# A change to a kernel

A Trainium2 kernel in raw Bass. Each change is traced through the code before it is run; then its result is given, and at the end why.

## The inputs

From the reference program:

~~~python
D_MODEL = 1024
BATCH = 1
SEQ = 512
DEPTH = 2
DEC_BATCH = 8
DEC_SEQ = 1
PAST_LEN = 4096
PAGE_SIZE = 128
D_MIX = 2 * D_MODEL
CONV_WIDTH = 4
CHUNK = 64
NORM_EPS = 1e-6
SSD_WIDTH = D_MIX // 2
SSD_HEAD_DIM = 64
SSD_HEADS = SSD_WIDTH // SSD_HEAD_DIM
SSD_GROUPS = 2
SSD_HPG = SSD_HEADS // SSD_GROUPS
SSD_STATE = 128
SSD_CONV_DIM = SSD_WIDTH + 2 * SSD_GROUPS * SSD_STATE
RET_WIDTH = D_MIX // 4
RET_HEADS = 4
RET_HEAD_DIM = RET_WIDTH // RET_HEADS
ROPE_BASE = 10000.0
LRU_WIDTH = D_MIX // 4
LRU_BLOCKS = 8
LRU_BLOCK_DIM = LRU_WIDTH // LRU_BLOCKS
LRU_C = 8.0
IN_WIDTH = SSD_WIDTH + SSD_CONV_DIM + SSD_HEADS + 4 * RET_WIDTH + 2 * LRU_WIDTH
PEER_KEYS = 128
PEER_EXPERTS = PEER_KEYS * PEER_KEYS
PEER_HEADS = 8
PEER_TOPK = 16
PEER_QUERY_DIM = 256
PEER_HALF = PEER_QUERY_DIM // 2
PEER_TOKEN_BLOCK = 256
kernel_name = 'hymba_ssd_retnet_rglru_peer_step'
~~~

The reference program's inputs, by name, type and shape:

~~~text
x_prompt: float32 [1, 512, 1024]
x_sample: float32 [8, 1, 1024]
state_ssd: float32 [2, 8, 16, 128, 64]
state_ssd_conv: float32 [2, 8, 3, 1536]
state_ret: float32 [2, 8, 4, 128, 128]
state_lru: float32 [2, 8, 512]
state_lru_conv: float32 [2, 8, 3, 512]
norm1_w: float32 [2, 1024]
w_in: float32 [2, 1024, 5648]
ssd_conv_w: float32 [2, 4, 1536]
ssd_conv_b: float32 [2, 1536]
ssd_dt_bias: float32 [2, 16]
ssd_a_log: float32 [2, 16]
ssd_d: float32 [2, 16]
ssd_norm_w: float32 [2, 1024]
lru_conv_w: float32 [2, 4, 512]
lru_conv_b: float32 [2, 512]
lru_wa: float32 [2, 8, 64, 64]
lru_ba: float32 [2, 512]
lru_wi: float32 [2, 8, 64, 64]
lru_bi: float32 [2, 512]
lru_lambda: float32 [2, 512]
w_out: float32 [2, 2048, 1024]
norm2_w: float32 [2, 1024]
peer_wq: float32 [2, 1024, 2048]
peer_keys: float32 [2, 8, 2, 128, 128]
peer_u: float32 [2, 16384, 1024]
peer_v: float32 [2, 16384, 1024]
final_norm_w: float32 [1024]
~~~

## The kernel

This version passes the check below. Parts that the changes do not touch are left out, as marked.

~~~python
from contextlib import ExitStack
import numpy as np
import concourse.bass as bass
from concourse import mybir
F32 = mybir.dt.float32
U32 = mybir.dt.uint32
ACT = mybir.ActivationFunctionType
ALU = mybir.AluOpType
AX = mybir.AxisListType
DEPTH, D, SEQ, NS = 2, 1024, 512, 8
T = SEQ + NS
HALF = T // 2
PAST = 4096
EPS = 1e-6
KT = D // 128
H_SSD, P_SSD, N_SSD = 16, 64, 128
H_RET, D_RET = 4, 128
KEYS, H_PEER, TOPK = 128, 8, 16
HC = 2 * H_PEER
SLOTS = H_PEER * TOPK
CH = 128
NCH = SEQ // CH
XBC, XR, KV, Q, Z, G, GATE = 0, 12, 16, 24, 28, 36, 40
NT = 44
Y_SSD, Y_RET, MIX = 16, 24, 28
UNITS = NT + 16 + 16
RING = 4
TILES_L = 1 + NT + 8 + 16
GRP, NG = 1, KEYS
NB, BT, EARLY = 6, 44, 1
TG = 4
NTG = KEYS // TG
TT = 128
SIDE, DENSE = 392, 264
QUADS = BT // 4
NQ = NB * QUADS
AB = 8
BLOCKS = [(0, 128)] + [(256 + 88 * i, 88) for i in range(3)] + [(128, 128)]
NBLK, ND = len(BLOCKS), 3
STEPS = 73
PIECES = (NBLK - 1) * STEPS
PAIRS, NROW = 5, 10
LAG = 6
SG = 4
NSG = SLOTS // SG
EXPERTS = KEYS * KEYS
TURN_IN, TURN_SAMPLE, TURN_CHUNK, TURN_OUT, TURN_QUERY = 52, 8, 8, 26, 34
TURN_ONE = TURN_SAMPLE + TURN_CHUNK
ONE_AT, LATE_AT = TURN_IN, TURN_IN + TURN_ONE
def pieces_due(s):
    if s < 65:
        return min(PIECES, -(-9 * (s + 1) // 2))
    return min(PIECES + NQ, PIECES + 3 * (s - 64) // 2)
def tile_of(s):
    if s < 65:
        return int(7 + 1.06 * s)
    if s < 109:
        return int(76 + 0.75 * (s - 65))
    return int(109 + 0.484 * (s - 109))
def tile_of_piece(p):
    return tile_of(2 * p / 9)
EXP_AT = {6: 0} | {tile_of_piece((m - 1) * STEPS + 62) + 1: m for m in range(1, NBLK)}
TURN_AT = {tile_of_piece(m * STEPS) + 3: m for m in range(1, ND + 1)}
GELU_AT = {g: tile_of(2 * g + 1) + 3 for g in range(SLOTS // 2)}
QUADS_FROM = 80
def quads_after(i):
    return range(max(i - QUADS_FROM, 0) * 2, min(max(i + 1 - QUADS_FROM, 0) * 2, NQ))
ROWS_AT = 1
def sums_due(n):
    return NSG if n == NTG - 1 else 0 if n <= ROWS_AT else int((n - 1) * 1.07)
def pair_uses(b):
    return (SLOTS + PAIRS - 1 - b // 2) // PAIRS
def row_uses(b):
    return pair_uses(b) + (SLOTS + NROW - 1 - b) // NROW
C_N1, C_N2, C_CW, C_CB, C_D, C_NW, C_BA, C_BI, C_LAM, NCOL = 0, 8, 16, 80, 96, 104, 112, 116, 120, 124
K_COS, K_SIN, K_PERM, K_ID, K_MASK, K_DM, K_GAM, K_TE, K_IOTA, K_ONE, K_FW, NCST = np.cumsum(
    [0, T, T, 128, 128, 128, 4 * CH, 4 * CH, 4, 128, 128, 8]).tolist()
CHEAD = 16
GAMMA_CH = [float((1.0 - 2.0 ** (-5 - h)) ** CH) for h in range(H_RET)]
GAMMA = [float(1.0 - 2.0 ** (-5 - h)) for h in range(H_RET)]
SCALE = D_RET ** -0.5
def decoder_step(nc, x, w, wdt, keys, u_tab, v_tab, cols, heads, cbuf, h0, wblk, s_ssd, s_ret, cst, gates, early,
                 y, o_ssd_p, o_ret_p, o_tail, o_cbuf, o_lru, o_ssd_s, o_ret_s):
    with ExitStack() as ctx:
        def sb(name, shape):
            return ctx.enter_context(nc.sbuf_tensor(name, shape, F32))
        def sem(name):
            return ctx.enter_context(nc.semaphore(name))
        xT = sb("xT", [128, KT, T])
        hT = sb("hT", [128, KT, T])
        ring = sb("ring", [128, RING, 8, 128])
        C = sb("C", [128, NCST])
        mask = ctx.enter_context(nc.sbuf_tensor("mask", [128, 2, 128], mybir.dt.bfloat16))
        col = sb("col", [128, NCOL])
        head = sb("head", [H_SSD, 2])
        cb = sb("cb", [128, 16, 3, NS])
        cbn = sb("cbn", [128, 16, 3, NS])
        tail = sb("tail", [128, 16, 3])
        lru0 = sb("lru0", [128, 4, NS])
        lruo = sb("lruo", [128, 4, 1 + NS])
        blk = sb("blk", [128, 8, 128])
        wd = sb("wd", [128, 8, 16])
        eps = sb("eps", [128, 1])
        ramp = sb("ramp", [128, 1])
        c8 = sb("c8", [128, 6, 4])
        nA = sb("nA", [H_SSD, 1])
        PN = NT * T
        AN = PN + 12808
        AR = sb("AR", [128, AN])
        P = AR[:, 0:PN].rearrange("p (i t) -> p i t", t=T)
        top = [PN]
        def take(shape):
            n = int(np.prod(shape))
            ap = AR[:, top[0]:top[0] + n]
            top[0] += n
            assert top[0] <= AN, (top[0], AN)
            if len(shape) == 2:
                ap = ap.rearrange("p (a b) -> p a b", b=shape[1])
            if len(shape) == 3:
                ap = ap.rearrange("p (a b c) -> p a b c", b=shape[1], c=shape[2])
            return ap
        xc = take((24, CH))
        vdt = take((H_SSD, P_SSD))
        vend = take((H_SSD, P_SSD))
        btok = take((2, CH))
        vtok = take((H_RET, CH))
        kend = take((H_RET, CH))
        sc = take((2, CH))
        mr = take((H_RET, CH))
        dec = take((2, 4, CH))
        ec = take((2, 4, CH))
        cd = take((H_SSD,))
        tok = take((3, H_SSD))
        crow = take((4, CH))
        S = take((H_SSD, P_SSD))
        Sr = take((H_RET, D_RET))
        top[0] = PN
        rs = take((T,))
        cv = take((2, T))
        rt = take((2, T))
        dtr = take((T,))
        rows_tmp = take((4, T))
        top[0] = PN
        RW = H_SSD * P_SSD + H_SSD + H_RET * D_RET
        tk_s = take((RW,))
        rm_s = take((RW,))
        st_s_t = [take((H_SSD, P_SSD)) for _ in range(RING)]
# ... lines 148 to 151 left out
        R_CUM, R_NCUM, R_DT, R_TE = range(4)
        def row(i):
            return (rows_kept[0:H_SSD, i, :] if i < 4 else rows_tmp[0:H_SSD, i - 4, :])
        top[0] = PN + T
        rr, la, lt = (take((4, T)) for _ in range(3))
        u_rows = [nc.dram_tensor(f"u_rows{l}", (EXPERTS, D), F32, kind="Internal").ap() for l in range(DEPTH)]
        u_parts = [u.rearrange("(n c b i) (a x) -> n a i c b x", c=2, b=4, i=32, a=4) for u in u_rows]
        u_single = [u.rearrange("(n b i) (a x) -> n a i b x", b=4, i=32, a=4) for u in u_rows]
        v_rows = v_tab.rearrange("l i p e d -> (l i p e) d")
        hidden = [nc.dram_tensor(f"hidden{l}", (NTG, 128, TG * SIDE), F32, kind="Internal").ap() for l in range(DEPTH)]
        hid_one = [h.rearrange("g p (c o) -> (g p c) o", o=1) for h in hidden]
        hid_dense = [h.rearrange("g p (e t) -> g p e t", t=SIDE) for h in hidden]
        gate_tiles = gates.rearrange("n p c -> (n p c)").rearrange("(g p n c) -> n p g c", g=NTG, p=128, n=NB)
        gate_rows = gates.rearrange("n p c -> (n p c)").rearrange("(g p c) -> g p c", g=NTG, p=128)
        top[0] = 28 * T
        early_in, early_out = [take((KT * 128,)) for _ in range(4)], [take((2, KT * 128)) for _ in range(2)]
        top[0] = 4096
        late_in, late_out = [take((KT * 128,)) for _ in range(2)], [take((2, KT * 128)) for _ in range(2)]
        top[0] = PN + 11360
        hT_flat = hT.rearrange("p k t -> p (k t)")
        chunk_in = [take((KT * 128,)), hT_flat[:, 4 * T:4 * T + KT * 128]]
        chunk_out = hT_flat[:, 6 * T:6 * T + KT * 128]
        sample_in = [chunk_in[0], AR[:, 40 * T + KT * 128:40 * T + 2 * KT * 128]]
        sample_out = AR[:, 40 * T:40 * T + KT * 128]
        top[0] = 0
        room = [take((4096,))]
        row_buf = [take((D,)) for _ in range(6)]
        row_buf += [ring[:, i, :, :].rearrange("p a b -> p (a b)") for i in range(RING)]
        QUERY = top[0]
        room += [take((4096,))]
        U = [r.rearrange("p (e k c) -> p e k c", e=TG, k=KT) for r in room]
        V = [r.rearrange("p (e d) -> p e d", d=D) for r in room]
# ... lines 184 to 193 left out
        CHOICE = top[0]
# ... lines 195 to 205 left out
        oh = cand.rearrange("p h (k j) -> p (h k) j", j=TOPK)
        top[0] = QUERY
        kT = take((HC, KEYS))
        qT = take((HC, T))
        top[0] = CHOICE
        stage = [take((KEYS, BT)) for _ in range(2)]
        Ah = take((AB, 128))
        Bh = take((AB, 128))
        top[0] = CHOICE
        gt = [take((NB * TG * BT,)).rearrange("p (n c) -> p n c", n=NB) for _ in range(2)]
        W = [take((TG, DENSE)) for _ in range(2)]
        PS = ctx.enter_context(nc.psum_tensor("PS", [128, 8, 512], F32))
        ident, ones = C[:, K_ID:K_ID + 128], C[:, K_ONE:K_ONE + 128]
        iota = C[:, K_IOTA:K_IOTA + 128]
        def halves(bank):
            return PS[:, bank:bank + 2, 0:HALF]
        def two(ap):
            return ap.rearrange("p (h t) -> p h t", h=2)
        def hs(i):
            return slice(i * HALF, (i + 1) * HALF)
        ld_x, ld_small, ld_keys = sem("ld_x"), sem("ld_small"), sem("ld_keys")
        ld_w = [sem(f"ld_w{i}") for i in range(RING)]
# ... lines 228 to 234 left out
        ck_0 = sem("ck_0")
        ck_x, ck_r = sem("ck_x"), sem("ck_r")
        ck_t, ck_tok, ck_atok = sem("ck_t"), sem("ck_tok"), sem("ck_atok")
        ck_s, ck_sc, ck_mr = sem("ck_s"), sem("ck_sc"), sem("ck_mr")
        ck_seg, ck_exp, ck_m = sem("ck_seg"), sem("ck_exp"), sem("ck_m")
        ck_y, ck_yr, ck_ye = sem("ck_y"), sem("ck_yr"), sem("ck_ye")
# ... lines 241 to 269 left out
        def apart(eng):
            eng.sem_inc(passed, 1)
        class Order:
            def __init__(self, eng, s):
                self.eng, self.s, self.n, self.settled = eng, s, 0, 0
            def restart(self):
                assert self.settled == self.n
                apart(self.eng)
                self.eng.sem_clear(self.s)
                self.n = self.settled = 0
            def mark(self, ins):
                ins.then_inc(self.s, 1)
                self.n += 1
            def settle(self):
                self.eng.wait_ge(self.s, self.n)
                self.settled = self.n
            def then(self, ins):
                self.mark(ins)
                self.settle()
# ... lines 289 to 301 left out
                def load_unit(g, s):
                    sp.dma_start(ring[:, s, :, :], w[l, g * RING + s]).then_inc(ld_w[s], 16)
# ... lines 304 to 321 left out
                def load_u(j):
                    sp.dma_start(U[j % 2], u_tab[l, TG * j:TG * j + TG].rearrange("i p k e -> p i k e")).then_inc(ld_u[j % 2], 16)
                def load_v(i):
                    sp.dma_start(V[i % 2], v_tab[l, TG * i:TG * i + TG].rearrange("i p e d -> p (i e) d")).then_inc(ld_v[i % 2], 16)
# ... lines 326 to 329 left out
                def load_gates(i):
                    sp.dma_start(gt[i % 2].rearrange("p n c -> p (n c)"), gate_rows[i]).then_inc(ld_g[i % 2], 16)
                def load_hidden(i):
                    sp.wait_ge(h_out[i % 2], 16 * (l * (NTG // 2) + i // 2 + 1))
                    apart(sp)
                    sp.dma_start(W[i % 2], hid_dense[l][i, :, :, SIDE - DENSE:SIDE]).then_inc(ld_p[i % 2], 16)
# ... lines 336 to 362 left out
        def _(pool):
            for l in range(DEPTH):
# ... lines 365 to 371 left out
                def load_tile(i, buf, done):
                    pool.dma_start(buf.rearrange("p (k e) -> p k e", k=KT), u_tab[l, i]).then_inc(done, 16)
                def store_pair(i, out):
                    o = out[i // 2 % 2].rearrange("p c (b x) -> p c b x", b=4)
                    for a in range(4):
                        pool.dma_start(u_parts[l][i // 2, a], o[32 * a:32 * a + 32]).then_inc(r_st[i // 2 % 2], 16)
                def turn_early():
                    for i in range(4):
                        load_tile(i, early_in[i], r_first[i])
                    for i in range(TURN_IN):
                        pool.wait_ge(r_tp, l * KEYS + i + 1)
                        if i + 4 < TURN_IN:
                            load_tile(i + 4, early_in[i % 4], r_first[i % 4])
                        if i % 2:
                            store_pair(i, early_out)
                def store_one(i, out):
                    pool.wait_ge(r_tp, l * KEYS + ONE_AT + i + 1)
                    for a in range(4):
                        pool.dma_start(u_single[l][ONE_AT + i, a], out.rearrange("p (b x) -> p b x", b=4)[32 * a:32 * a + 32]).then_inc(r_one, 16)
                def load_one(i, bufs):
                    load_tile(ONE_AT + i, bufs[i % 2], r_ld[i % 2])
                def turn_late(first, last):
                    for i in range(first, last):
                        if i < LATE_AT + 2:
                            load_tile(i, late_in[i % 2], r_ld[i % 2])
                    for i in range(first, last):
                        pool.wait_ge(r_tp, l * KEYS + i + 1)
                        if i + 2 < KEYS:
                            load_tile(i + 2, late_in[i % 2], r_ld[i % 2])
                        if i % 2:
                            store_pair(i, late_out)
# ... lines 403 to 407 left out
                def load_state(n):
                    b = n % RING
                    pool.wait_ge(st_s[b], 32 * (l * (NS // RING) + n // RING) + 1)
                    apart(pool)
                    pool.dma_start(st_s_t[b], s_ssd[l, n]).then_inc(ld_s[b], 16)
                    pool.dma_start(sr_s_t[b], s_ret[l, n]).then_inc(ld_s[b], 16)
# ... lines 414 to 421 left out
                    store_one(n, sample_out)
                    if n + 2 < TURN_SAMPLE:
                        load_one(n + 2, sample_in)
                    if n + RING < NS:
                        load_state(n + RING)
                pool.wait_ge(ck_0, l + 1)
                apart(pool)
                for i in range(TURN_SAMPLE, TURN_SAMPLE + 2):
                    load_one(i, chunk_in)
                for c in range(NCH):
                    pool.wait_ge(ck_seg, 4 * (l * NCH + c) + 1)
                    rows = hT[0:H_SSD, 0:4, 0:SEQ].rearrange("p i (c j) -> p i c j", j=CH)
                    pool.tensor_copy(crow[0:H_SSD, :, :], rows[:, :, c, :]).then_inc(ck_r, 1)
                    for i in range(TURN_SAMPLE + max(2 * c - 1, 0), TURN_SAMPLE + 2 * c + 1):
                        store_one(i, chunk_out)
                        if i + 2 < TURN_ONE:
                            load_one(i + 2, chunk_in)
                store_one(TURN_ONE - 1, chunk_out)
                pool.wait_ge(ck_S, 7 * NCH * (l + 1) + 1)
                apart(pool)
                pool.dma_start(o_ssd_p[l], S.rearrange("p a b -> p (a b)")).then_inc(st_p, 16)
                pool.dma_start(o_ret_p[l], Sr.rearrange("p a b -> p (a b)")).then_inc(st_p, 16)
                pool.wait_ge(ck_ye, 2 * NCH * (l + 1) + 1)
                pool.wait_ge(mixin, 16 * (l + 1))
                pool.tensor_tensor(P[:, G:G + 4, :], P[:, Y_RET:Y_RET + 4, :], P[:, G:G + 4, :], ALU.mult).then_inc(yn_g, 1)
                pool.wait_ge(st_p, 32 * l + 32)
# ... lines 448 to 461 left out
                def gather(table, offset, a, s, b):
                    pool.indirect_dma_start(row_buf[b], None, table, bass.IndirectOffsetOnAxis(row_at[:, a, s:s + 1], 0),
                                            offset).then_inc(ld_row[b], 16)
                def gather_u(s):
                    if s >= PAIRS:
                        pool.wait_ge(e_dot, l * SLOTS + s - PAIRS + 1)
                    gather(u_rows[l], 0, 0, s, 2 * (s % PAIRS))
                def gather_v(s):
                    if s >= PAIRS:
                        pool.wait_ge(e_sum, 2 * l * SLOTS + s - PAIRS + 1)
                    gather(v_rows, l * EXPERTS * D, 0, s, 2 * (s % PAIRS) + 1)
                def gather_side(k):
                    for s in range(k * SG, k * SG + SG):
                        b = s % NROW
                        if s < NROW:
                            before = PAIRS * (pair_uses(b) - 1) + b // 2
                            if b % 2:
                                pool.wait_ge(e_sum, 2 * l * SLOTS + before + 1)
                            else:
                                pool.wait_ge(e_dot, l * SLOTS + before + 1)
                        else:
                            pool.wait_ge(e_sum, (2 * l + 1) * SLOTS + s - NROW + 1)
                        gather(v_rows, l * EXPERTS * D, 1, s, b)
                def pick_hidden(k):
                    for s in range(k * SG, k * SG + SG):
                        pool.indirect_dma_start(hid[:, s:s + 1], None, hid_one[l],
                                                bass.IndirectOffsetOnAxis(hid_at[:, s:s + 1], 0)).then_inc(ld_h[k % 8], 16)
# ... lines 489 to 515 left out
        def _(pe):
            mm = pe.matmul
            def sums(src, bank, done, base):
                for k in range(KT):
                    pe.wait_ge(done, base + k + 1)
                    for h in range(2):
                        last = mm(PS[:, bank + h, 0:HALF], ones, src[:, k, hs(h)], start=(k == 0), stop=(k == KT - 1))
                return last
            def unit(l, g, s, b, k0, k1, src, first=True, final=True, normed=None):
                pe.wait_ge(ld_w[s], (l * (UNITS // RING) + g) * 16 + 16)
                for h in range(2):
                    for k in range(8):
                        if normed is not None and h == 0:
                            pe.wait_ge(n_h, normed + k + 1)
                        last = mm(PS[:, 2 * b + h, 0:HALF], ring[:, s, k, :], src[:, k0 + k, hs(h)],
                                  start=(first and k == 0), stop=(final and k == 7), skip_group_check=True)
                return last
            pe.wait_ge(ld_x, 32)
            for l in range(DEPTH):
# ... lines 535 to 538 left out
                for h in range(2):
                    for k in range(KT):
                        if h == 0:
                            pe.wait_ge(n_h, 2 * l * KT + k + 1)
                        last = mm(PS[0:H_SSD, 6 + h, 0:HALF], wd[:, k, :], hT[:, k, hs(h)], start=(k == 0), stop=(k == KT - 1))
                last.then_inc(pj, 1)
                def project(g, s):
                    pe.wait_ge(pj_free, tile0 + g * RING + s + 2)
                    unit(l, g, s, s % 2, 0, 8, hT).then_inc(pj, 1)
# ... lines 548 to 550 left out
                for i in range(4):
                    project(7, i)
                    pe.wait_ge(raw, 28 * l + 28)
                    for j, t0 in enumerate((KV, Q)):
                        pe.wait_ge(rot_x, l * 8 + i * 2 + 1)
                        for h in range(2):
                            last = mm(PS[:, 4 + 2 * j + h, 0:HALF], C[:, K_PERM:K_PERM + 128],
                                      P[:, t0 + i, hs(h)], start=True, stop=True)
                        last.then_inc(rot_p, 1)
                pe.wait_ge(act_x, 16 * l + 16 + 1)
# ... lines 561 to 564 left out
                for i in range(4):
                    pe.transpose(PS[0:NS, 6, i * 128:(i + 1) * 128], P[:, KV + 4 + i, SEQ:T], ident)
                for i, r in enumerate((R_DT, R_CUM)):
                    last = pe.transpose(PS[0:NS, 7, i * H_SSD:(i + 1) * H_SSD], row(r)[:, SEQ:T], C[0:H_SSD, K_ID:K_ID + H_SSD])
                last.then_inc(s_t, 1)
                with pe.Fori(0, NS // RING) as i:
                    for s in range(RING):
# ... lines 572 to 575 left out
                        for g in range(2):
                            mm(PS[:, 4 + g, :], one, rm_s[0:NS, g * 512:(g + 1) * 512], start=True, stop=True)
                        mm(PS[:, 6, :], one, rm_s[0:NS, D + H_SSD:RW], start=True, stop=True)
                        pe.wait_ge(s_ye, n + 1)
                        mm(PS[:, 7, 0:H_SSD], one, rm_s[0:NS, D:D + H_SSD], start=True, stop=True).then_inc(s_bc, 1)
                        project(i + 8, s)
                        pe.wait_ge(s_new, n + 1 + 1)
                        cur = bass.ds(i * RING + s + SEQ, 1)
                        for j in range(8):
                            mm(PS[:, 7, H_SSD + j:H_SSD + j + 1], st_s_t[s][:, 2 * j:2 * j + 2, :], P[:, XBC + 10 + j // 4, cur],
                               start=True, stop=True, skip_group_check=True)
                        for h in range(H_RET):
                            last = mm(PS[:, 7, H_SSD + 8 + h:H_SSD + 9 + h], sr_s_t[s][:, h, :], P[:, Q + h, cur],
                                      start=True, stop=True, skip_group_check=True)
                        last.then_inc(s_y, 1)
                for s in range(RING):
                    project(10, s)
                pe.wait_ge(pj_free, tile0 + 1 + NT + 2)
                pe.wait_ge(s_ye, NS * (l + 1) + 1)
                apart(pe)
                with pe.Fori(0, NCH) as c:
                    it = l * NCH + c
                    pe.wait_ge(ck_x, 2 * it + 2)
                    pe.wait_ge(ck_r, it + 1)
                    pe.wait_ge(ck_ye, 2 * it + 1)
                    for i in range(8):
                        pe.transpose(PS[:, i // 4, (i % 4) * CH:(i % 4 + 1) * CH], xc[:, i, :], ident)
                    for i in range(4):
                        pe.transpose(PS[:, 4, i * CH:(i + 1) * CH], xc[:, 16 + i, :], ident)
                    pe.wait_ge(ck_S, 7 * it + 1)
                    for i in range(2):
                        pe.transpose(PS[:, 2, i * CH:(i + 1) * CH], xc[:, 8 + i, :], ident)
                    for i in range(4):
                        pe.transpose(PS[:, 3, i * CH:(i + 1) * CH], xc[:, 12 + i, :], ident)
                    for i in range(3):
                        last = pe.transpose(PS[:, 7, i * H_SSD:(i + 1) * H_SSD], crow[0:H_SSD, R_NCUM + i, :], C[0:H_SSD, K_ID:K_ID + H_SSD])
                    last.then_inc(ck_t, 1)
                    for g in range(2):
                        mm(PS[:, 5, g * CH:(g + 1) * CH], xc[:, 8 + g, :], xc[:, 10 + g, :], start=True, stop=True)
                    for h in range(H_RET):
                        last = mm(PS[:, 6, h * CH:(h + 1) * CH], xc[:, 12 + h, :], xc[:, 20 + h, :], start=True, stop=True)
                    last.then_inc(ck_s, 1)
                    def decays(q):
                        if q == 0:
                            pe.wait_ge(ck_tok, 4 * it + 1)
                            pe.wait_ge(ck_atok, 2 * it + 1)
                        elif q == 1:
                            pe.wait_ge(ck_mr, 2 * it + 1)
                            pe.wait_ge(ck_tok, 4 * it + 4)
                        else:
                            pe.wait_ge(ck_exp, 20 * it + 5 * (q - 1))
                        seg, cum = 7 - q % 2, 2 + q % 2
                        mm(PS[:, seg, :], mask[:, 0, :], mask[:, 1:2, :].to_broadcast([128, 4, CH]),
                           start=True, stop=False, skip_group_check=True)
                        for r in range(4):
                            h = 4 * q + r
                            pick = C[0:H_SSD, K_ID + h:K_ID + h + 1].to_broadcast([H_SSD, CH])
                            o = slice(r * CH, (r + 1) * CH)
                            mm(PS[:, seg, o], pick, crow[0:H_SSD, 0, :], start=False, stop=(r == 3), skip_group_check=True)
                            last = mm(PS[:, cum, o], pick, crow[0:H_SSD, 0, :], start=True, stop=True)
                        last.then_inc(ck_seg, 1)
                    def outputs(q):
                        pe.wait_ge(ck_m, 12 * it + 3 * q + 3 + 1)
                        if q == 0:
                            pe.wait_ge(ck_tok, 4 * it + 3)
                        for r in range(4):
                            h = 4 * q + r
                            p0 = 64 * (h % 2)
                            o = PS[p0:p0 + 64, h // 8, (h // 2 % 4) * CH:(h // 2 % 4 + 1) * CH]
                            mm(o, vdt[:, h, :], dec[:, q % 2, r, :], start=True, stop=False, skip_group_check=True)
                            last = mm(o, S[:, h, :], ec[:, q % 2, r, :], start=False, stop=True, skip_group_check=True)
                        last.then_inc(ck_y, 1)
                    decays(0)
# ... lines 649 to 651 left out
                    for h in range(H_RET):
                        o = PS[:, 4, h * CH:(h + 1) * CH]
                        mm(o, vtok[:, h, :], mr[:, h, :], start=True, stop=False, skip_group_check=True)
                        last = mm(o, Sr[:, h, :], xc[:, 20 + h, :], start=False, stop=True, skip_group_check=True)
                    last.then_inc(ck_yr, 1)
                    outputs(0)
# ... lines 658 to 661 left out
                    pe.wait_ge(ck_sc, it + 1)
                    mm(PS[:, 5, :], btok[:, 0, :], vend[:, 0:8, :], start=True, stop=True)
                    outputs(3)
                    pe.wait_ge(ck_exp, 20 * it + 20)
                    mm(PS[:, 2, :], btok[:, 1, :], vend[:, 8:16, :], start=True, stop=True)
                    for h in range(H_RET):
                        last = mm(PS[:, 3, h * CH:(h + 1) * CH], kend[:, h, :], vtok[:, h, :], start=True, stop=True)
                    last.then_inc(ck_st, 1)
                pe.wait_ge(ck_ye, 2 * NCH * (l + 1) + 1)
                for n in range(8):
# ... lines 672 to 674 left out
                    for h in range(2):
                        last = mm(PS[:, 6 * j + h, 0:HALF], blk[:, 4 * j + i, :], P[:, XR + i, hs(h)], start=True, stop=True)
                    last.then_inc(lr_p, 1)
                pe.wait_ge(yn_sq, 9 * l + 1)
                pe.wait_ge(lr_a, 8 * l + 8)
                pe.wait_ge(ck_S, 7 * NCH * (l + 1) + 1)
                for h in range(H_RET):
                    mm(PS[:, h, :], ones, P[:, 8 + h, 0:SEQ], start=True, stop=True)
                for h in range(H_RET):
                    last = mm(PS[:, 6, h * NS:(h + 1) * NS], ones, P[:, 8 + h, SEQ:T], start=True, stop=True)
                last.then_inc(yn_ss, 1)
                sums(P, 4, yn_sq, 9 * l + 1).then_inc(yn_ss, 1)
                with pe.Fori(0, 2) as g:
                    pe.wait_ge(yn_m, 9 * l + 8)
                    for s in range(RING):
                        pe.wait_ge(pj_free, tile0 + NT + g * RING + s)
                        unit(l, NT // RING + 2 * g, s, s, MIX, None, P, final=False).then_inc(w_half, 1)
                    pe.wait_ge(yn_m, 9 * l + 9)
                    pe.wait_ge(lr_h, 3 * l + 3)
                    for s in range(RING):
                        unit(l, NT // RING + 2 * g + 1, s, s, MIX + 8, None, P, first=False).then_inc(pj, 1)
                pe.wait_ge(pj_free, tile0 + NT + 1 + 5 + 2)
                sums(hT, 0, n_sq, (2 * l + 1) * KT).then_inc(n_ss, 1)
# ... lines 698 to 701 left out
                def scores(m):
                    t0, c = BLOCKS[m]
                    if m > 1:
                        pe.wait_ge(q_sc, l * NBLK + m - 1)
                    for j in range(HC):
                        last = mm(PS[0:c, 4 - m % 2 * 4 + j // 4, (j % 4) * KEYS:(j % 4 + 1) * KEYS], qT[:, j, t0:t0 + c], kT[:, j, :],
                                  start=True, stop=True)
                    last.then_inc(q_s, 1)
                def token_rows():
                    pe.wait_ge(q_sc, l * NBLK + 4)
                    for k in range(KT):
                        last = pe.transpose(PS[:, k // 4, (k % 4) * 128:(k % 4 + 1) * 128], hT[:, k, 0:TT], ident)
                    last.then_inc(x_tp, 1)
                def turn(m):
                    c = BLOCKS[m][1]
                    pe.wait_ge(q_g, l * ND + m)
                    if l * ND + m > 1:
                        pe.wait_ge(q_tr, l * ND + m - 1)
                    for j in range(3):
                        last = pe.transpose(PS[:, 4, j * c:(j + 1) * c], gij[0:c, j, :], C[0:c, K_ID:K_ID + c])
                    last.then_inc(q_tp, 1)
                def product(j, e):
                    i = j * TG + e
                    if i > 3:
                        pe.wait_ge(m_gelu, l * NTG * TG + i - 3)
                    for k in range(KT):
                        last = mm(PS[:, i % 4, 0:SIDE], U[j % 2][:, e, k, :], hT[:, k, T - SIDE:T], start=(k == 0), stop=(k == KT - 1))
                    last.then_inc(m_h, 1)
                def gate_quad(q):
                    n = l * NQ + q
                    if n > 1:
                        pe.wait_ge(g_cp, n - 1)
                    pe.wait_ge(g_ab, (n + 1) * 5)
                    for r in range(4):
                        s = (4 * q + r) % AB
                        last = mm(PS[:, 5 + q % 2, r * KEYS:(r + 1) * KEYS], Bh[:, s, :], Ah[:, s, :], start=True, stop=True)
                    last.then_inc(g_mm, 1)
                pe.wait_ge(ld_keys, 16 * l + 16)
# ... lines 740 to 759 left out
                def results(i):
                    n, b = l * NTG + i, i % 2
                    pe.wait_ge(ld_v[b], 16 * (n // 2 + 1))
                    pe.wait_ge(m_w, (n + 1) * TG)
                    for d in range(KT):
                        if n * KT + d > 3:
                            pe.wait_ge(m_acc, n * KT + d - 3)
                        for e in range(TG):
                            last = mm(PS[:, d % 4, 0:DENSE], V[b][:, e, d * 128:(d + 1) * 128], W[b][:, e, :],
                                      start=(e == 0), stop=(e == TG - 1))
                        last.then_inc(m_y, 1)
                def feature_rows(a):
                    n = l * 2 + a
                    pe.wait_ge(e_sum, (n + 1) * SLOTS)
                    if n > 0:
                        pe.wait_ge(y_add, 2 * n)
                    for k in range(KT):
                        last = pe.transpose(PS[:, 4 + 3 * (k // 4), (k % 4) * TT:(k % 4 + 1) * TT], y_tok[:, k * 128:(k + 1) * 128], ident)
                    last.then_inc(y_tp, 1)
# ... lines 779 to 785 left out
        def _(act):
            A = act.activation
            own = Order(act, a_seq)
            def norm(m, ready, base):
                for k in range(KT):
                    if base + k + 1 > 0:
                        act.wait_ge(ready, base + k + 1)
                    A(hT[:, k, :], xT[:, k, :], ACT.Square).then_inc(n_sq, 1)
                act.wait_ge(n_ss, m + 1)
                A(two(rs), halves(0), ACT.Sqrt, bias=eps[:, 0:1], scale=1.0 / D).then_inc(n_rt, 1)
            act.wait_ge(ld_x, 32)
            act.wait_ge(dt_q, 1)
            for l in range(DEPTH):
# ... lines 799 to 805 left out
                def take_tile(g, s, func, done):
                    act.wait_ge(pj, tile0 + g * RING + s + 2)
                    own.then(A(two(P[:, g * RING + s, :]), halves(2 * (s % 2)), func))
                    act.sem_inc(pj_free, 1)
                    act.sem_inc(w_free, 1)
                    act.sem_inc(done, 1)
                def activate(g, s, func):
                    act.wait_ge(conv, 16 * l + g * RING + s + 1)
                    A(P[:, g * RING + s, :], cv[:, s % 2, :], func).then_inc(act_x, 1)
                def group_loop(a, b, func, done, post=None, post_func=None):
                    with act.Fori(a, b) as g:
                        own.restart()
                        for s in range(RING):
                            take_tile(g, s, func, done)
                            if post is not None:
                                activate(g - post, s, post_func)
# ... lines 822 to 829 left out
                A(row(R_TE)[:, 0:SEQ], row(R_TE)[:, 0:SEQ], ACT.Exp).then_inc(dt_e, 1)
                A(row(R_CUM)[:, SEQ:T], row(4)[:, SEQ:T], ACT.Exp).then_inc(dt_e, 1)
                group_loop(2, 5, ACT.Copy, raw, 2, ACT.Silu)
                group_loop(5, 6, ACT.Copy, raw, 2, ACT.Copy)
# ... lines 834 to 838 left out
                with act.Fori(0, NS // RING) as i:
                    own.restart()
                    for s in range(RING):
                        n = l * NS + i * RING + s
                        take_tile(i + 8, s, ACT.Silu, mixin)
                        act.wait_ge(s_y, n + 1)
                        A(P[:, Y_SSD:Y_SSD + 12, bass.ds(i * RING + s + SEQ, 1)], PS[:, 7, H_SSD:H_SSD + 12].unsqueeze(2), ACT.Copy).then_inc(s_ye, 1)
                        act.dma_start(o_ssd_s[l, i * RING + s], st_s_t[s].rearrange("p a b -> p (a b)")).then_inc(st_s[s], 16)
                        act.dma_start(o_ret_s[l, i * RING + s], sr_s_t[s].rearrange("p a b -> p (a b)")).then_inc(st_s[s], 16)
# ... lines 848 to 923 left out
                def take_scores(m):
                    n, c = l * NBLK + m, BLOCKS[m][1]
                    act.wait_ge(q_s, n + 1)
                    o = 4 - m % 2 * 4
                    A(s_sb[m][0:c].rearrange("p a b -> p (a b)"), PS[0:c, o:o + 4, :].rearrange("p a b -> p (a b)"), ACT.Copy).then_inc(q_sc, 1)
                def take_tokens():
                    act.wait_ge(x_tp, l + 1)
                    A(hx.rearrange("p (a k j) -> p k a j", a=4, k=KT), PS[:, 0:2, :].rearrange("p b (k a j) -> p (b k) a j", a=4, j=32),
                      ACT.Copy).then_inc(x_cp, 1)
                def dense_gelu(j, e):
                    i = j * TG + e
                    act.wait_ge(m_h, l * NTG * TG + i + 1)
                    if l * NTG + j > 1:
                        act.wait_ge(h_out[j % 2], 16 * (l * (NTG // 2) + j // 2))
                    A(h_buf[j % 2][:, e, :], PS[:, i % 4, 0:SIDE], ACT.Gelu).then_inc(m_gelu, 1)
                def gate_exps(m):
                    n, c = l * NBLK + m, BLOCKS[m][1]
                    act.wait_ge(q_sm, n + 1)
                    g = gij[0:c, 0, :] if 0 < m <= ND else gate[:, m // ND, :]
                    A(g, g, ACT.Exp).then_inc(q_ex, 1)
                def take_turned(m):
                    c = BLOCKS[m][1]
                    act.wait_ge(q_tp, l * ND + m)
                    A(gijT[:, :, (m - 1) * c:m * c], PS[:, 4, 0:3 * c].rearrange("p (a c) -> p a c", a=3), ACT.Copy).then_inc(q_tr, 1)
                def dot_gelu(g):
                    act.wait_ge(e_dot, l * SLOTS + 2 * g + 2)
                    A(dots[:, 2 * g:2 * g + 2], dots[:, 2 * g:2 * g + 2], ACT.Gelu).then_inc(e_act, 1)
                def gate_quad(q):
                    n, b = l * NQ + q, q // QUADS % 2
                    act.wait_ge(g_mm, n + 1)
                    stores = l * (NB // 2) + q // QUADS // 2
                    if q % QUADS == 0 and stores > 0:
                        act.wait_ge(g_out[b], 16 * stores)
                    o = 4 * (q % QUADS)
                    A(stage[b][:, :, o:o + 4].rearrange("p k t -> p t k"),
                      PS[:, 5 + q % 2, :].rearrange("p (t k) -> p t k", k=KEYS), ACT.Copy).then_inc(g_cp, 1)
                    if q % QUADS == QUADS - 1:
                        act.wait_ge(g_cp, n + 1)
                        act.dma_start(gate_tiles[q // QUADS], stage[b].rearrange("p (g r) t -> p g (r t)", r=TG)).then_inc(g_out[b], 16)
# ... lines 963 to 989 left out
        def _(dve):
            own = Order(dve, v_seq)
            ts, tt, stt = dve.tensor_scalar, dve.tensor_tensor, dve.scalar_tensor_tensor
            def norm(m, w_col):
                dve.wait_ge(n_rt, m + 1)
                own.then(dve.reciprocal(rs, rs))
                for k in range(KT):
                    stt(hT[:, k, :], xT[:, k, :], w_col[:, k:k + 1], rs, ALU.mult, ALU.mult).then_inc(n_h, 1)
            def log1p_of(e, s, w, acc):
                own.then(ts(s, e, 2.0, None, ALU.add))
                own.then(dve.reciprocal(s, s))
                own.then(tt(s, e, s, ALU.mult))
                own.then(tt(w, s, s, ALU.mult))
                own.then(ts(acc, w, 1.0 / 17, None, ALU.mult))
                for k in (15, 13, 11, 9, 7, 5, 3):
                    own.then(stt(acc, acc, 1.0 / k, w, ALU.add, ALU.mult))
                own.then(stt(acc, acc, 1.0, s, ALU.add, ALU.mult))
            dve.memset(eps[:, :], EPS).then_inc(dt_q, 1)
            dve.wait_ge(ld_x, 32)
            own.then(tt(AR[:, 0:128], ident, iota, ALU.mult))
            own.then(dve.tensor_reduce(ramp[:, 0:1], AR[:, 0:128], AX.X, ALU.add))
            dve.tensor_copy(mask[:, 0, :], ident)
            dve.tensor_copy(mask[:, 1, :], C[:, K_MASK:K_MASK + CH])
            for l in range(DEPTH):
                own.restart()
                tile0 = l * TILES_L
                def turn(src, dst):
                    dve.transpose(dst.rearrange("p (b k j) -> p b k j", b=4, k=KT), src.rearrange("p (k b j) -> p b k j", b=4, k=KT)).then_inc(r_tp, 1)
                def turn_early(i):
                    p = i // 2
                    dve.wait_ge(r_first[i % 4], 16 * (l * (TURN_IN // 4) + i // 4 + 1))
                    if i % 2 == 0 and l * 28 + p // 2 > 0:
                        dve.wait_ge(r_st[p % 2], 64 * (l * 28 + p // 2))
                    turn(early_in[i % 4], early_out[p % 2][:, i % 2, :])
                def turn_one(i, bufs, out):
                    dve.wait_ge(r_ld[i % 2], 16 * (l * 38 + i // 2 + 1))
                    if l * TURN_ONE + i > 0:
                        dve.wait_ge(r_one, 64 * (l * TURN_ONE + i))
                    turn(bufs[i % 2], out)
                def turn_late(i):
                    p = i // 2
                    dve.wait_ge(r_ld[i % 2], 16 * (l * 38 + TURN_ONE // 2 + p + 1))
                    if i % 2 == 0:
                        dve.wait_ge(r_st[p % 2], 64 * (l * 28 + TURN_IN // 4 + p // 2))
                    turn(late_in[i % 2], late_out[p % 2][:, i % 2, :])
# ... lines 1035 to 1061 left out
                for c in range(NCH):
                    o = slice(c * CH, (c + 1) * CH)
                    own.mark(dve.tensor_tensor_scan(row(R_CUM)[:, o], C[0:H_SSD, K_ONE:K_ONE + CH], row(4)[:, o], 0.0, ALU.mult, ALU.add))
                own.settle()
                cum4 = row(R_CUM)[:, 0:SEQ].rearrange("p (c j) -> p c j", j=CH)
                own.mark(ts(row(R_NCUM)[:, 0:SEQ], row(R_CUM)[:, 0:SEQ], -1.0, None, ALU.mult))
                own.then(tt(row(R_TE)[:, 0:SEQ].rearrange("p (c j) -> p c j", j=CH),
                            cum4[:, :, CH - 1:CH].to_broadcast([H_SSD, NCH, CH]), cum4, ALU.subtract))
                dve.sem_inc(dt_q, 1)
                for i in range(9, 16):
# ... lines 1072 to 1100 left out
                with dve.Fori(0, 4) as i:
                    own.restart()
                    for j, t0 in enumerate((KV, Q)):
                        X = P[:, t0 + i, :]
# ... lines 1105 to 1118 left out
                for i in range(NS // RING):
                    for b in range(RING):
# ... lines 1121 to 1124 left out
                        dve.wait_ge(s_bc, n + 1)
                        ts(rm_s[0:NS, :], tk_s[0:NS, :], C[0:NS, bass.ds(i * RING + b + K_ID, 1)], None, ALU.mult).then_inc(s_rm, 1)
                        turn_one(i * RING + b, sample_in, sample_out)
                        dve.wait_ge(ld_s[b], 32 * (l * (NS // RING) + i + 1))
# ... lines 1129 to 1150 left out
                for c in range(NCH):
# ... lines 1152 to 1154 left out
                    X = PS[:, 0:2, :].rearrange("p b (h q) -> p (b h) q", q=P_SSD)
# ... lines 1156 to 1167 left out
                    for q in range(4):
# ... lines 1169 to 1171 left out
                        dve.wait_ge(ck_exp, 20 * it + 5 * q + 5)
                        dve.tensor_copy(cd[:, 4 * q:4 * q + 4].unsqueeze(2), ec[:, q % 2, :, CH - 1:CH]).then_inc(ck_m, 1)
                        dve.wait_ge(ck_m, 12 * it + 3 * q + 1 + 1)
                        tt(dec[:, q % 2, :, :], dec[:, q % 2, :, :], sc[:, g:g + 1, :].to_broadcast([128, 4, CH]), ALU.mult).then_inc(ck_m, 1)
                        tt(ec[:, q % 2, :, :], ec[:, q % 2, :, :], xc[:, 10 + g:11 + g, :].to_broadcast([128, 4, CH]), ALU.mult).then_inc(ck_m, 1)
                    dve.wait_ge(ck_y, 4 * it + 4)
                    own.then(tt(S, S, bc(cd, P_SSD), ALU.mult))
# ... lines 1179 to 1221 left out
                for g in range(2):
# ... lines 1223 to 1226 left out
                    for m in range(RING):
                        dve.wait_ge(pj, tile0 + NT + 1 + g * RING + m + 1)
                        X = two(xT[:, g * RING + m, :])
# ... lines 1230 to 1241 left out
                def top_part(vals, R, rows_, out, ids, part):
                    half, what = (0, 0, 0, 1, 1)[part], ("max", "find", "drop", "max", "find")[part]
                    o = slice(8 * half, 8 * half + 8)
                    for i in rows_:
                        if what == "max":
                            own.mark(dve.max(out[R, i, o], vals[R, i, :]))
                        elif what == "find":
                            own.mark(dve.max_index(ids[R, i, o], out[R, i, o], vals[R, i, :]))
                        else:
                            own.mark(dve.match_replace(vals[R, i, :], out[R, i, o], vals[R, i, :], -3.0e38))
                def choose(m, step):
# ... lines 1253 to 1269 left out
                    elif step == 61:
# ... lines 1271 to 1277 left out
                        tt(g_tok.rearrange("p (h k) -> p h k", k=TOPK), c_top[R],
                           c_top[R, :, 0:1].to_broadcast([c, H_PEER, TOPK]), ALU.subtract).then_inc(q_sm, 1)
                    elif step == 62:
                        own.mark(dve.tensor_copy(j_f[R], j_u[R]))
# ... lines 1282 to 1315 left out
                def onehots(q):
                    n, s = l * NQ + q, 4 * q % AB
                    if q == 0:
                        own.settle()
                        dve.wait_ge(q_tr, ND * (l + 1))
                    if n >= AB // 4:
                        dve.wait_ge(g_mm, n - AB // 4 + 1)
                    for r in range(4):
                        t = slice(4 * q + r, 4 * q + r + 1)
                        ts(Ah[:, s + r, :], iota, gijT[:, 1, t], gijT[:, 0, t], ALU.is_equal, ALU.mult).then_inc(g_ab, 1)
                    tt(Bh[:, s:s + 4, :], iota.unsqueeze(1).to_broadcast([128, 4, KEYS]),
                       gijT[:, 2, 4 * q:4 * q + 4].unsqueeze(2).to_broadcast([128, 4, KEYS]), ALU.is_equal).then_inc(g_ab, 1)
                def dot(s):
                    b = 2 * (s % PAIRS)
                    dve.wait_ge(ld_row[b], 16 * (l * row_uses(b) + s // PAIRS + 1))
                    dve.tensor_tensor_reduce(row_buf[b], row_buf[b], hx, 1.0, 0.0, ALU.mult, ALU.add, dots[:, s:s + 1]).then_inc(e_dot, 1)
                def add_row(a, s, b):
                    g = (2 * l + a) * SLOTS + s
                    if s == 0:
                        if 2 * l + a > 0:
                            dve.wait_ge(y_tp, 2 * l + a)
                        ts(y_tok, row_buf[b], cf[:, a, s:s + 1], None, ALU.mult).then_inc(e_sum, 1)
                    else:
                        dve.wait_ge(e_sum, g)
                        stt(y_tok, row_buf[b], cf[:, a, s:s + 1], y_tok, ALU.mult, ALU.add).then_inc(e_sum, 1)
                def weigh(s):
                    if s % 2 == 0:
                        dve.wait_ge(e_act, l * (SLOTS // 2) + s // 2 + 1)
                        own.then(tt(cf[:, 0, s:s + 2], dots[:, s:s + 2], gate[:, 0, s:s + 2], ALU.mult))
                    b = 2 * (s % PAIRS) + 1
                    dve.wait_ge(ld_row[b], 16 * (l * row_uses(b) + s // PAIRS + 1))
                    add_row(0, s, b)
# ... lines 1348 to 1362 left out
                def gating(i):
                    n, b = l * NTG + i, i % 2
                    dve.wait_ge(ld_g[b], 16 * (n // 2 + 1))
                    dve.wait_ge(ld_p[b], 16 * (n // 2 + 1))
                    for e in range(TG):
                        tt(W[b][:, e, :].rearrange("p (n c) -> p n c", c=BT), W[b][:, e, :].rearrange("p (n c) -> p n c", c=BT),
                           gt[b][:, :, e * BT:(e + 1) * BT], ALU.mult).then_inc(m_w, 1)
                def adding(i):
                    for d in range(KT):
                        dve.wait_ge(m_y, (l * NTG + i) * KT + d + 1)
                        X = xT[:, d, T - DENSE:T]
                        tt(X, X, PS[:, d % 4, 0:DENSE], ALU.add).then_inc(m_acc, 1)
                def weighted_sum(k):
                    o = slice(k * SG, k * SG + SG)
                    dve.wait_ge(ld_h[k % 8], 16 * SG * (l * (NSG // 8) + k // 8 + 1))
                    own.then(tt(cf[:, 1, o], hid[:, o], gate[:, 1, o], ALU.mult))
                    for s in range(k * SG, k * SG + SG):
                        b = s % NROW
                        dve.wait_ge(ld_row[b], 16 * (l * row_uses(b) + pair_uses(b) + s // NROW + 1))
                        add_row(1, s, b)
                def add_rows(a):
                    dve.wait_ge(y_tp, l * 2 + a + 1)
                    for i in range(2):
                        X = xT[:, 4 * i:4 * i + 4, a * TT:(a + 1) * TT]
                        tt(X, X, PS[:, 4 + 3 * i, :].rearrange("p (k c) -> p k c", c=TT), ALU.add).then_inc(y_add, 1)
# ... lines 1388 to 1404 left out
def kernel(**inputs):
# ... lines 1406 to 1408 left out
    def feat(a):
        return a.reshape(DEPTH, -1, 128).transpose(0, 2, 1)
# ... lines 1411 to 1445 left out
    ang = np.tile((inv[:, None] * pos[None, :]).astype(np.float32), (2, 1)).astype(np.float64)
# ... lines 1447 to 1453 left out
    gam = np.tile(np.concatenate([np.exp((np.arange(CH) + 1) * g) for g in lg])[None], (128, 1))
    te = np.stack([np.exp((CH - 1 - np.arange(CH)) * g) * SCALE for g in lg], axis=1)
    cst = np.concatenate([np.cos(ang), np.sin(ang), perm, np.eye(128), mask, dm, gam, te,
                          np.tile(np.arange(128.0)[None], (128, 1)), np.ones((128, 128))], axis=1).astype(np.float32)
# ... lines 1458 to 1463 left out
    args = {n: nc.dram_tensor(n, a.shape, F32, kind="ExternalInput").ap() for n, a in ins.items()}
    args["gates"] = nc.dram_tensor("gates", (NB, 128, KEYS * BT), F32, kind="Internal").ap()
    args["early"] = nc.dram_tensor("early", (EARLY, 128, GRP * T), F32, kind="Internal").ap()
    args |= {n: nc.dram_tensor(n, s, F32, kind="ExternalOutput").ap() for n, s in outs.items()}
# ... lines 1468 to 1481 left out
~~~

## The check

Each version is built for the chip and then run in the instruction-level simulator with its race detector on. The run must end, and the outputs must be finite and agree with the reference within bounds. A version can fail by a data race, a semaphore race, a deadlock, NaN or inf, wrong values, a read of memory that it has not written, or a refusal by the build. The simulator fills memory that was never written with NaN and refuses most reads of bytes that still belong to an earlier tile.

## Change 1, to the kernel above

~~~diff
--- before.py
+++ after.py
@@ -94,6 +94,7 @@
         col = sb("col", [128, NCOL])
         head = sb("head", [H_SSD, 2])
         cb = sb("cb", [128, 16, 3, NS])
+        in_quad, of_quad = sb("in_quad", [H_SSD, 4]), sb("of_quad", [H_SSD, 4])
         cbn = sb("cbn", [128, 16, 3, NS])
         tail = sb("tail", [128, 16, 3])
         lru0 = sb("lru0", [128, 4, NS])
@@ -132,6 +133,7 @@
         cd = take((H_SSD,))
         tok = take((3, H_SSD))
         crow = take((4, CH))
+        crow_q = take((4, CH))
         S = take((H_SSD, P_SSD))
         Sr = take((H_RET, D_RET))
         top[0] = PN
@@ -167,7 +169,7 @@
         early_in, early_out = [take((KT * 128,)) for _ in range(4)], [take((2, KT * 128)) for _ in range(2)]
         top[0] = 4096
         late_in, late_out = [take((KT * 128,)) for _ in range(2)], [take((2, KT * 128)) for _ in range(2)]
-        top[0] = PN + 11360
+        top[0] = PN + 11776
         hT_flat = hT.rearrange("p k t -> p (k t)")
         chunk_in = [take((KT * 128,)), hT_flat[:, 4 * T:4 * T + KT * 128]]
         chunk_out = hT_flat[:, 6 * T:6 * T + KT * 128]
@@ -432,6 +434,8 @@
                     pool.wait_ge(ck_seg, 4 * (l * NCH + c) + 1)
                     rows = hT[0:H_SSD, 0:4, 0:SEQ].rearrange("p i (c j) -> p i c j", j=CH)
                     pool.tensor_copy(crow[0:H_SSD, :, :], rows[:, :, c, :]).then_inc(ck_r, 1)
+                    pool.tensor_tensor(crow_q[0:H_SSD, :, :], rows[:, R_CUM:R_CUM + 1, c, :].to_broadcast([H_SSD, 4, CH]),
+                                       in_quad[:, :].unsqueeze(2).to_broadcast([H_SSD, 4, CH]), ALU.mult).then_inc(ck_r, 1)
                     for i in range(TURN_SAMPLE + max(2 * c - 1, 0), TURN_SAMPLE + 2 * c + 1):
                         store_one(i, chunk_out)
                         if i + 2 < TURN_ONE:
@@ -596,7 +600,7 @@
                 with pe.Fori(0, NCH) as c:
                     it = l * NCH + c
                     pe.wait_ge(ck_x, 2 * it + 2)
-                    pe.wait_ge(ck_r, it + 1)
+                    pe.wait_ge(ck_r, 2 * it + 1)
                     pe.wait_ge(ck_ye, 2 * it + 1)
                     for i in range(8):
                         pe.transpose(PS[:, i // 4, (i % 4) * CH:(i % 4 + 1) * CH], xc[:, i, :], ident)
@@ -627,12 +631,11 @@
                         seg, cum = 7 - q % 2, 2 + q % 2
                         mm(PS[:, seg, :], mask[:, 0, :], mask[:, 1:2, :].to_broadcast([128, 4, CH]),
                            start=True, stop=False, skip_group_check=True)
-                        for r in range(4):
-                            h = 4 * q + r
-                            pick = C[0:H_SSD, K_ID + h:K_ID + h + 1].to_broadcast([H_SSD, CH])
-                            o = slice(r * CH, (r + 1) * CH)
-                            mm(PS[:, seg, o], pick, crow[0:H_SSD, 0, :], start=False, stop=(r == 3), skip_group_check=True)
-                            last = mm(PS[:, cum, o], pick, crow[0:H_SSD, 0, :], start=True, stop=True)
+                        if q == 0:
+                            pe.wait_ge(ck_r, 2 * it + 2)
+                        pick = of_quad[:, q:q + 1].to_broadcast([H_SSD, CH])
+                        mm(PS[:, seg, :], pick, crow_q[0:H_SSD, :, :], start=False, stop=True, skip_group_check=True)
+                        last = mm(PS[:, cum, :], pick, crow_q[0:H_SSD, :, :], start=True, stop=True)
                         last.then_inc(ck_seg, 1)
                     def outputs(q):
                         pe.wait_ge(ck_m, 12 * it + 3 * q + 3 + 1)
@@ -1008,6 +1011,9 @@
             dve.wait_ge(ld_x, 32)
             own.then(tt(AR[:, 0:128], ident, iota, ALU.mult))
             own.then(dve.tensor_reduce(ramp[:, 0:1], AR[:, 0:128], AX.X, ALU.add))
+            quads = C[0:H_SSD, K_ID:K_ID + H_SSD]
+            own.then(dve.tensor_reduce(of_quad[:, :].unsqueeze(2), quads.rearrange("p (q r) -> p q r", r=4), AX.X, ALU.add))
+            own.then(dve.tensor_reduce(in_quad[:, :].unsqueeze(2), quads.rearrange("p (q r) -> p r q", r=4), AX.X, ALU.add))
             dve.tensor_copy(mask[:, 0, :], ident)
             dve.tensor_copy(mask[:, 1, :], C[:, K_MASK:K_MASK + CH])
             for l in range(DEPTH):
~~~

### Trace

1. Hunks in order.
- SBUF tensors `in_quad` and `of_quad`, `[16, 4]` F32 each, are added.
- `crow_q = take((4, CH))` is inserted in the AR chunk area before `S` and `Sr`.
- The base of `chunk_in[0]` moves from `PN + 11360` to `PN + 11776`.
- Pool gains a `tensor_tensor` into `crow_q` with a second `ck_r` increment per chunk.
- PE's wait on `ck_r` goes from `it + 1` to `2 * it + 1`.
- `decays(q)` replaces four pairs of 128-column matmuls with one pair of 512-column matmuls, on banks `seg` (7 or 6) and `cum` (2 or 3), and waits `ck_r >= 2 * it + 2` at q = 0.
- DVE gains two `tensor_reduce` instructions that fill the two small tensors.

2. Space for the `sb` tensors, in bytes per partition.
- xT 16640, hT 16640, ring 16384, C 2716 * 4 = 10864, mask 512, col 496, head 8, cb and cbn 3072, tail 192, lru0 128, lruo 144, blk 4096, wd 512, eps, ramp and nA 12, c8 96.
- These sum to 69796. AR is (22880 + 12808) * 4 = 142752. The total is 212548.
- The Trainium skill's SBUF page gives about 208 KiB usable, which is 212992. Two tensors of 16 bytes give 212580. Rounding every tensor to 32 bytes gives 212768. Both fit on what is printed.

3. Contents of the small tensors. `quads` is the 16x16 identity.
- Viewed `p q r` and reduced over r, `of_quad[h, q]` is 1 where h // 4 == q.
- Viewed `p r q` and reduced over q, `in_quad[h, r]` is 1 where h % 4 == r.
- For q = 0, r = 3 the product is nonzero only at h = 3; for q = 2, r = 1 only at h = 9; for q = 3, r = 3 only at h = 15. So h = 4q + r, as in the removed `pick`.
- `crow_q[h, r, j]` is `rows[h, R_CUM, c, j] * in_quad[h, r]`, with R_CUM = 0, the row that `crow[0:H_SSD, 0, :]` held. The arithmetic agrees.

4. Are those tensors written before use? DVE issues both reductions with `own.then`, which waits for their completion, before its layer loop and so before any `r_tp` increment. Pool's `store_one` in the sample loop waits `r_tp`, and that precedes the chunk loop. PE reads `of_quad` only after `ck_r >= 2 * it + 2`, an increment from Pool. That chain orders both readers.

5. The new PE operands. The moving operand `crow_q[0:H_SSD, :, :]` is 4 * 128 = 512 columns, and the output is 512 fp32, one 2 KiB bank: legal under the PSUM page's one-bank rule. On `seg`, the mask matmul with `start=True` covers all 512 columns, so the following `start=False` adds everywhere. On `cum`, `start=True` overwrites the whole bank. Both operands begin at partition 0. `last` is the `cum` matmul, and matmuls complete in program order, so `ck_seg` still marks the pair as complete.

6. The `ck_r` counts. After trip `it` the total is 2 * it + 2.
- it = 0: the copy gives 1, the product 2; PE waits 1, then 2.
- it = 3, layer 0: 7, then 8. it = 7, layer 1: 15, then 16.
- The copy comes first on Pool's strict FIFO queue, and both run on partitions 0 to 15, which belong to one Q7 core. So the value 2 * it + 1 means the copy has finished.
- Overwriting `crow_q` waits `ck_seg >= 4 * it + 1`, which means the four `decays` of the previous trip are done, given an initial increment of 1 that falls in unprinted code. The neighbouring `crow` copy relies on the same wait.

7. Does the AR layout still hold? Offsets from PN, in floats:
- xc 0 to 3072, vdt to 4096, vend to 5120, btok to 5376, vtok to 5888, kend to 6400, sc to 6656, mr to 7168, dec to 8192, ec to 9216, cd to 9232, tok to 9280, crow to 9792.
- `crow_q` runs to 10304, `S` to 11328, `Sr` to 11840.
- Before the change `Sr` ended at 11328 and the turn buffer began at 11360, so the two were disjoint. Now the buffer begins at 11776 and ends at 12800, under 12808, so the assert in `take` is satisfied.
- But 11776 is less than 11840. `chunk_in[0]` shares 64 floats with `Sr`, at `Sr` indices 448 to 511, which are head 3, columns 64 to 127. All 128 partitions are involved.

8. Are both live together? `Sr` is the retention state: PE reads it every chunk in `mm(o, Sr[:, h, :], xc[:, 20 + h, :], ...)`, and after the last chunk Pool stores it with `pool.dma_start(o_ret_p[l], Sr...)`.
- `chunk_in[0]` receives `load_tile` DMAs for even indices. Before the loop, i = 8 goes there. At c = 0, `store_one(8)` is followed by load 10 into `chunk_in[0]`. At c = 1, indices 9 and 10 bring loads 11 and 12. At c = 2, indices 11 and 12 bring loads 13 and 14. At c = 3 no i is below 14, so nothing more is loaded.
- Loads 8, 10, 12 and 14 therefore all write table data into `Sr` head 3 while the state is carried.

9. Does anything order them? A load is issued after `store_one`'s wait on `r_tp`, which says that the previous turn was read, not that the accesses to `Sr` in the same chunk are done. Its completion goes to `r_ld[0]`, and the printed waiter is DVE's `turn_one`. PE's read of `Sr` has no wait on `r_ld`, and Pool's issue has no wait for PE's retention matmul or for the DVE update of `Sr` in the same chunk. The DMA page says landing is known only from the full completion count. So load 12, in flight between the turns of 10 and 12, is unordered with the accesses to `Sr` around it. DVE's update lines and the places of its turns are left out. Moving a turn before or after the update leaves another of these accesses uncovered, since a load lies between every two even turns.

10. Would a lucky order save the values? No. Table floats replace state in 64 columns of head 3, spoiling later chunk outputs and `o_ret_p`. The wrong result follows even without the conflict.

11. Ranking. The small tensors, the matmul merge and the `ck_r` counts close. The overlap of `Sr` and `chunk_in[0]` does not: DMA writes meet PE reads and DVE writes of the same SBUF bytes with no wait between them. With the race detector on, that should be reported during the first layer's chunk loop, ahead of the comparison of values, which would also fail. The forecast is a data race.

Verdict before the run: it fails with a data race (chance of passing: 3 in 100).

### Result

The version failed with a data race.

~~~text
RaceCondition: Single-core race (core 0)
READ(AR) without proper synchronization with prior op WRITE(AR) that updates r_ld0 to 80, but this READ only waited on r_ld0 >= 64. The prior op is SDMA packets on SWDGE queue 0 (qPoolDynamic) engines 0,1,2,3,4,5,6,7,8,9,10,11,12,13,14,15 (#218 on engine 0).
Prior Instruction I-1375 :  PL DMACopy out=[dt.float32@AR_set+34656:[[35688, 128], [1, 1024]]] in=[dt.float32@u_tab_set+7864320:[[1024, 128], [1, 1024]]] queue=qPoolDynamic mode=Copy oob_is_err=True cce_op=AluOpType.bypass single_packet=False ant_dge_precooked=False  update:S[r_ld0]+=16
Current Instruction I-6911 :  PE Matmult out=[dt.float32@PS_set+2432:[[4096, 128], [1, 128]]] in=[dt.float32@AR_set+25824:[[35688, 128], [1, 128]], dt.float32@AR_set+34592:[[35688, 128], [1, 128]]] start_tensor_calc=False stop_tensor_calc=True tile_size=(128, 128) tile_position=(0, 0)  update:S[ck_yr]++1
~~~

## Trying a fix

Steps 7 to 9 found this: less PN = 22880, the DMA's AR_set+34656 is `chunk_in[0]` at 11776, and the Matmult's AR_set+34592 is `Sr` head 3 at 11712. The repair gives back `crow` row 0, which no printed PE line now reads.

~~~diff
--- before.py
+++ after.py
@@ -133,5 +133,5 @@
         cd = take((H_SSD,))
         tok = take((3, H_SSD))
-        crow = take((4, CH))
+        crow = take((3, CH))
         crow_q = take((4, CH))
         S = take((H_SSD, P_SSD))
@@ -434,5 +434,5 @@
                     pool.wait_ge(ck_seg, 4 * (l * NCH + c) + 1)
                     rows = hT[0:H_SSD, 0:4, 0:SEQ].rearrange("p i (c j) -> p i c j", j=CH)
-                    pool.tensor_copy(crow[0:H_SSD, :, :], rows[:, :, c, :]).then_inc(ck_r, 1)
+                    pool.tensor_copy(crow[0:H_SSD, :, :], rows[:, R_NCUM:R_TE + 1, c, :]).then_inc(ck_r, 1)
                     pool.tensor_tensor(crow_q[0:H_SSD, :, :], rows[:, R_CUM:R_CUM + 1, c, :].to_broadcast([H_SSD, 4, CH]),
                                        in_quad[:, :].unsqueeze(2).to_broadcast([H_SSD, 4, CH]), ALU.mult).then_inc(ck_r, 1)
@@ -613,5 +613,5 @@
                         pe.transpose(PS[:, 3, i * CH:(i + 1) * CH], xc[:, 12 + i, :], ident)
                     for i in range(3):
-                        last = pe.transpose(PS[:, 7, i * H_SSD:(i + 1) * H_SSD], crow[0:H_SSD, R_NCUM + i, :], C[0:H_SSD, K_ID:K_ID + H_SSD])
+                        last = pe.transpose(PS[:, 7, i * H_SSD:(i + 1) * H_SSD], crow[0:H_SSD, i, :], C[0:H_SSD, K_ID:K_ID + H_SSD])
                     last.then_inc(ck_t, 1)
                     for g in range(2):
~~~

`crow` ends at 9664, `crow_q` at 10176, `S` at 11200 and `Sr` at 11712, 64 floats below `chunk_in[0]` at 11776. The three transposes still take R_NCUM, R_DT and R_TE in order. No space is added and the `ck_r` counts stay. What remains is a left-out reader of `crow` or waiter on `ck_r`, or a left-out buffer that meets the moved turn buffer; all seem unlikely. Chance of passing: 86 in 100.

The patched version passed the check.

The run confirms that with `Sr` ending at 11712 the check reports no race, and that the smaller `crow`, the copy from `R_NCUM` and the transposes' index `i` agree; no run tested a hunk alone, and the patched version was not run on a chip. The patch cures the overlap, adds no wait and keeps the whole change. It gives up only the copy of `crow` row 0. No other printed place needs mending.

## Why change 1 failed

The message reports a read that is not ordered with a DMA into its bytes. Such a read must either be finished before the DMA is issued or be ordered after its landing, as by a wait for the DMA's full count, which shows that the data has landed, as the Trainium skill's DMA page also says. Here the code has neither. A wait alone would not do, because the loads would still overwrite the carried state, so the buffers must be disjoint. Before the change `Sr` ended at 11328, below the base 11360, and that gap alone protected it. A chip would be harmed: `u_tab` data would land in the carried retention state (not run).

The trace in hindsight. The forecast was right, and by the right cause: step 7's layout sum decided it, and step 9 added the missing order. Step 8 says "At c = 3 no i is below 14, so nothing more is loaded"; false, the range is 13 and 14, and i = 13 loads 15, into `chunk_in[1]`, not into `Sr`. The overlapping loads 8, 10, 12 and 14 stand. Step 9 argued from load 12; the message names load 8. Its closing claim about moved turns, and step 6's initial `ck_seg` increment, rest on left-out lines. The pass of the patched version settles that the tensors of step 2 fit and, in the simulator, the merged matmuls and `ck_r` counts. Step 10's wrong values were not run.

To carry over. When a buffer is inserted into a hand-laid arena that also holds a buffer at a fixed base, whether or not that base is moved, add up every offset and compare the end of each tensor that is live together with that buffer with the base. An assert on the arena's end does not see an overlap inside it.
